# A change to a kernel

A Trainium2 kernel in Tile. Each change is traced through the code before it is run; then its result is given, and at the end why.

## The inputs

From the reference program:

~~~python
D_MODEL = 1024
BATCH = 1
SEQ = 1024
DEPTH = 1
GDN_HEADS = 4
GDN_HEAD_DIM = 128
GDN_WIDTH = GDN_HEADS * GDN_HEAD_DIM
ATT_HEADS = 4
ATT_HEAD_DIM = 128
ATT_WIDTH = ATT_HEADS * ATT_HEAD_DIM
CONV_WIDTH = 4
GDN_CHUNK = 64
DILATED_PATTERNS = ((128, 1), (512, 4), (2048, 16))
ATT_BLOCK = 128
ROPE_THETA = 500000.0
ROPE_DIMS = ATT_HEAD_DIM // 4
IN_SPLITS = (3 * GDN_WIDTH,
             4 * GDN_WIDTH,
             4 * GDN_WIDTH + GDN_HEADS,
             4 * GDN_WIDTH + 2 * GDN_HEADS,
             4 * GDN_WIDTH + 2 * GDN_HEADS + ATT_WIDTH,
             4 * GDN_WIDTH + 2 * GDN_HEADS + 2 * ATT_WIDTH)
IN_COLS = 4 * GDN_WIDTH + 2 * GDN_HEADS + 3 * ATT_WIDTH
N_GROUPS = 4
EXPERTS_PER_GROUP = 8
N_EXPERTS = N_GROUPS * EXPERTS_PER_GROUP
TOP_K_IN_GROUP = 2
EXPERT_FF = 512
MOE_BLOCK = 128
DEEPNORM_ALPHA = (2.0 * DEPTH) ** 0.25
DEEPNORM_BETA = (8.0 * DEPTH) ** -0.25
LN_EPS = 1e-5
RMS_EPS = 1e-6
F32 = jnp.float32
~~~

The reference program's inputs, by name, type and shape:

~~~text
x: float32 [1, 1024, 1024]
c: float32 [1, 1024]
positions: int32 [1, 1024]
w_ada: float32 [1, 1024, 6144]
b_ada: float32 [1, 6144]
w_in: float32 [1, 1024, 3592]
conv_w: float32 [1, 4, 1536]
a_log: float32 [1, 4]
dt_bias: float32 [1, 4]
gdn_norm_w: float32 [1, 128]
attn_norm_w: float32 [1, 128]
w_o: float32 [1, 1024, 1024]
ln1_g: float32 [1, 1024]
ln1_b: float32 [1, 1024]
w_router_group: float32 [1, 1024, 4]
b_router_group: float32 [1, 4]
w_router_expert: float32 [1, 1024, 32]
b_router_expert: float32 [1, 32]
w_gate: float32 [1, 32, 1024, 512]
w_up: float32 [1, 32, 1024, 512]
w_down: float32 [1, 32, 512, 1024]
ln2_g: float32 [1, 1024]
ln2_b: float32 [1, 1024]
~~~

## The kernel

This version passes the check below. Parts that the changes do not touch are left out, as marked.

~~~python
import math
import numpy as np
import concourse.bass as bass
import concourse.tile as tile
from concourse import mybir
from concourse.bass_types import dram_disjoint_views
F32 = mybir.dt.float32
F32R = mybir.dt.float32r
BF = mybir.dt.bfloat16
I32 = mybir.dt.int32
U32 = mybir.dt.uint32
AF = mybir.ActivationFunctionType
OP = mybir.AluOpType
AX = mybir.AxisListType
PSUM = bass.MemoryType.PSUM
DRAM = bass.MemoryType.DRAM
P = 128
D = 1024
S = 1024
NT = S // P
KD = D // P
# ... lines 22 to 24 left out
FF = 512
NE = 32
NG = 4
EG = 8
LN_EPS = 1e-5
# ... lines 30 to 34 left out
def const_tables():
# ... lines 36 to 38 left out
    c["ident"] = np.eye(P, dtype=f)
# ... lines 40 to 49 left out
    c["identc"] = np.tile(np.eye(32, dtype=f), (4, 1))
    u = np.arange(1024)
    dist = i[:, None] - (u[None, :] - 896)
    mult = ((dist <= 128).astype(int) + ((dist % 4 == 0) & (dist <= 512)) + (dist % 16 == 0))
# ... lines 54 to 67 left out
    pc[:, 0] = i
    pc[:, 1] = i // 32 + BIG
    pc[0:NE, 3] = CAPS
    pc[0:NE, 4] = BASES
    for k in range(2):
        pc[:, 8 + NT * k:8 + NT * (k + 1)] = 4.0 * (k * S + np.arange(NT)[None, :] * P + i[:, None]) - BIG
    c["pcol"] = pc
    return c
CAP_BLOCKS = [11, 9, 8, 6, 3, 3] + [2] * 11 + [1] * 12 + [3, 2, 2]
TE = 4
E0 = 4
NA = 3
BT_ = 32
BIG = 1048576.0
CAPS = [BT_ * b for b in CAP_BLOCKS]
BASES = [BT_ * sum(CAP_BLOCKS[:r]) for r in range(NE)]
NB = sum(CAP_BLOCKS)
NSLOT = NB * BT_
# ... lines 86 to 94 stand in the diff
    main = np.concatenate([c[n] for n in CONST_ORDER], 1).astype(np.float32)
    return {"k_main": np.ascontiguousarray(main), "k_amask": c["amask"]}
def const_slices():
    c = const_tables()
    o, out = 0, {}
    for n in CONST_ORDER:
        w = c[n].shape[1]
        out[n] = (o, w)
        o += w
    return out, o
def bc(ap, n):
    return ap.to_broadcast(n)
def build(nc, tc, I, out):
    V, A, G, T, SY = nc.vector, nc.scalar, nc.gpsimd, nc.tensor, nc.sync
    def mm(o, l, r, start=True, stop=True):
        return T.matmul(o, l, r, start=start, stop=stop)
    from contextlib import ExitStack
    es = ExitStack()
    with es:
        cp = es.enter_context(tc.tile_pool(name="cp", bufs=1))
        dp = es.enter_context(tc.tile_pool(name="dp", bufs=1, space=DRAM))
        sl, cw = const_slices()
        kc = cp.tile([P, cw], F32, name="kc")
        SY.dma_start(kc, I["k_main"])
        K = {n: kc[:, o:o + w] for n, (o, w) in sl.items()}
        ident = K["ident"]
# ... lines 121 to 125 left out
        mixd = dp.tile([8, P, S], F32, name="mixd")
        modd = dp.tile([4, D], F32, name="modd")
        h2d = dp.tile([S, D], F32, name="h2d")
        x1d = dp.tile([S, D], F32, name="x1d")
        y2d = nc.dram_tensor("y2d", [2 * S, D], F32)[:, :]
        p1 = ExitStack()
        hps = ExitStack()
        hp = hps.enter_context(tc.tile_pool(name="hp", bufs=1, side="right"))
        hhi = hp.tile([P, KD, S], F32R, name="hhi")
        rc = p1.enter_context(tc.tile_pool(name="rc", bufs=1))
        w_in = I["w_in"][0].rearrange("(k p) n -> p k n", p=P)
        wp = hps.enter_context(tc.tile_pool(name="wp", bufs=2, side="right"))
        def load_raw(col):
            raw = wp.tile([P, KD, P], F32, name="wraw", bufs=WR)
            SY.dma_start(raw, w_in[:, :, col:col + P])
            return raw
        def load_ada(n):
            i, k = divmod(n, KD)
            raw = adp.tile([P, D], F32, name="araw", bufs=2)
            SY.dma_start(raw, I["w_ada"][0, k * P:(k + 1) * P, 1024 * (2 + i):1024 * (3 + i)])
            return raw
        sc = cp.tile([P, KD], F32, name="sc")
        a0 = ExitStack()
        ap_ = a0.enter_context(tc.tile_pool(name="ap_", bufs=2))
        pas = ExitStack()
        pa = pas.enter_context(tc.tile_pool(name="pa", bufs=2, space=PSUM))
        c8 = ap_.tile([KD, P], F32, name="c8", bufs=1)
        A.dma_start(c8, I["c"][0].rearrange("(k p) -> k p", p=P))
        xt = []
        def load_x(t):
            x_ = ap_.tile([P, D], F32, name="x_", bufs=NT)
            SY.dma_start(x_, I["x"][0, t * P:(t + 1) * P, :])
            xt.append(x_)
# ... lines 159 to 161 left out
        for k in range(KD):
            w = ap_.tile([P, 2048], F32, name="wad", bufs=KD - 1)
            SY.dma_start(w, I["w_ada"][0, k * P:(k + 1) * P, 0:2048])
            wad.append(w)
# ... lines 166 to 170 left out
        for j in range(4):
            A.dma_start(badb[32 * j:32 * j + 32, :],
                        I["b_ada"][0:1, j * 512:(j + 1) * 512].to_broadcast([32, 512]))
        hst, hlo = {}, {}
        def x_cols(hf, pool, tag):
            for k in range(KD):
                px = pool.tile([P, 4, P], F32, name=tag, bufs=3)
                for t in range(4):
                    T.transpose(px[:, t, :], xt[hf * 4 + t][:, k * P:(k + 1) * P], ident)
# ... lines 180 to 183 left out
        T.transpose(pc8, c8, ident[0:KD, 0:KD])
        csig = ap_.tile([P, KD], F32, name="csig", bufs=1)
        A.activation(csig, pc8, AF.Tanh, scale=0.5)
        V.tensor_scalar(csig, csig, 0.5, 0.5, op0=OP.mult, op1=OP.add)
        V.tensor_tensor(sc, csig, pc8, op=OP.mult)
        def ada_group(ps, ws):
            for k in range(KD):
                for j in range(4):
                    mm(ps[32 * j:32 * j + 32, :], sc[:, k:k + 1].to_broadcast([P, 32]), ws[k][:, j * 512:(j + 1) * 512],
# ... lines 193 to 196 left out
        V.tensor_tensor(rows, pmod, badb, op=OP.add)
        pcol = pa.tile([P, 4, P], F32, name="pcol", bufs=1)
        for j in range(4):
            T.transpose(pcol[:, j, :], rows[:, j * P:(j + 1) * P], ident)
# ... lines 201 to 205 left out
        for hf in range(2):
            if hf == 1:
                pas.close()
                pps = ExitStack()
                pp = pps.enter_context(tc.tile_pool(name="pp", bufs=2, space=PSUM))
                x_cols(1, pp, "pg")
            for k in range(KD):
                sl_ = slice(hf * 512, hf * 512 + 512)
                A.activation(hhi[:, k, sl_], hst[k, hf], AF.Identity, bias=mcol[:, k:k + 1], scale=s1[:, k:k + 1])
# ... lines 215 to 217 left out
                (G if k % 2 else V).tensor_tensor(hlo[k, hf], ht, hhi[:, k, sl_].bitcast(F32), op=OP.subtract)
        a0.close()
        GEN, CH = 3, 3
        def split_w(raw):
# ... lines 222 to 224 left out
            G.tensor_tensor(lo, raw, hi.bitcast(F32), op=OP.subtract)
# ... lines 226 to 229 left out
        def ada_step(n):
            i, k = divmod(n, KD)
            c0 = 1024 * (2 + i)
            raw = adas.pop(n)
            if k == 0:
                state["acc"] = adp.tile([P, D], F32, name="acc", bufs=1)
# ... lines 236 to 238 left out
            if k == KD - 1:
# ... lines 240 to 243 left out
                for j in range(4):
                    A.dma_start(acc[32 * j:32 * j + 32, 0:256],
                                I["b_ada"][0:1, c0 + j * 256:c0 + (j + 1) * 256].to_broadcast([32, 256]))
                V.tensor_tensor(acc[:, 256:512], acc[:, 0:256], pm, op=OP.add)
                A.dma_start(modd[i].rearrange("(r c) -> r c", c=256), acc[0:P:32, 256:512])
        def proj_gen(i):
            name, col, fin = tasks[i]
            hi, lo = ws.pop(i)
            for hf in range(2):
                ps = pp.tile([P, 512], F32, name="pj", bufs=2)
                sl_ = slice(hf * 512, hf * 512 + 512)
                for k in range(KD):
                    if hf == 1 and k == 0:
                        if i + 1 in raws:
                            ws[i + 1] = split_w(raws.pop(i + 1))
                    n = 3 * k
                    for a_, b_ in ((hi, hhi[:, k, sl_]), (hi, hlo[k, hf]), (lo, hhi[:, k, sl_])):
                        mm(ps, a_[:, k, :], b_, start=(n == 0), stop=(n == 3 * KD - 1))
                        n += 1
                    if k == KD - 1:
                        g_ = fin(hf, ps)
                        next(g_)
                        post.append(g_)
# ... lines 267 to 269 left out
        def step_post():
            if post:
                try:
                    next(post[0])
                except StopIteration:
                    post.pop(0)
        def fill(n=1):
            for _ in range(n):
# ... lines 278 to 285 left out
                if state["gen"] is None:
                    if i not in ws:
                        ws[i] = split_w(raws.pop(i))
# ... lines 289 to 295 left out
        def need(name):
            while name not in done:
                assert state["i"] <= state["lim"], name
# ... lines 299 to 309 left out
        gp = gps.enter_context(tc.tile_pool(name="gp", bufs=1))
# ... lines 311 to 332 left out
        V.tensor_tensor(ang, ang, nr, op=OP.add)
# ... lines 334 to 340 left out
        bds = gp.tile([P, 512], F32, name="sq")
        V.memset(bds, 0.0)
        for hf in range(2):
# ... lines 344 to 354 left out
        for hf in range(2):
# ... lines 356 to 360 left out
        V.tensor_scalar(beta, beta, 0.5, 0.5, op0=OP.mult, op1=OP.add)
# ... lines 362 to 395 left out
        V.tensor_tensor(ed, gt, gc, op=OP.subtract)
# ... lines 397 to 411 left out
        def rsqrt(o, x, tag, power=-0.5):
            e = pio2[:, 0:1] if power < 0 else pio2[:, 1:2]
            G.tensor_tensor(o, x, e.to_broadcast(list(x.shape)), op=OP.pow)
# ... lines 415 to 452 left out
        def a_fin(h, i, sc_):
            def fin(hf, ps):
                pool, nb = apool[h]
# ... lines 456 to 476 left out
        def gdn_head(h, prev):
# ... lines 478 to 485 left out
            for hf in range(2):
# ... lines 487 to 495 left out
                sq = gp.tile([P, 4, P], F32, name="sq", bufs=1)
# ... lines 497 to 516 left out
                sq = gp.tile([P, 4, P], F32, name="sq", bufs=1)
# ... lines 518 to 563 left out
            V.tensor_tensor(Uc, K["identc"][:, None, :].to_broadcast([P, NT, 32]), BL, op=OP.subtract)
# ... lines 565 to 625 left out
            W2 = gp.tile([P, 4, P], F32, name="sq", bufs=1).rearrange("p a b -> p (a b)")
# ... lines 627 to 670 left out
            def finish():
# ... lines 672 to 679 left out
                for hf in range(2):
                    p = pch4()
                    for u in range(4):
                        T.transpose(p[:, u, :], o_sb[:, 4 * hf + u, :], ident)
# ... lines 684 to 693 left out
        def attn_head(h, akq, avf, prev, extra):
            for i in range(2):
                x_ = akq[0:32, i, :]
                sh = bp.tile([P, S], F32, name="sc_", bufs=4)[0:32]
                t1 = bp.tile([P, S], F32, name="sc_", bufs=4)[0:32]
                V.stream_shuffle(sh, x_, [(q + 16) % 32 for q in range(32)])
                G.tensor_tensor(t1, x_, cosT, op=OP.mult)
# ... lines 701 to 703 left out
            for hf in range(2):
                p = pg()
                for u in range(4):
                    t = 4 * hf + u
                    T.transpose(p[:, u, :], avf[:, t * P:(t + 1) * P], ident)
# ... lines 709 to 711 left out
            def score(qb):
                w = (qb + 1) * P
                sc_ = bp.tile([P, S], F32, name="sc_", bufs=4)
                pcs = [(0, min(w, 512))] + ([(512, w)] if w > 512 else [])
                for i, (c0, c1) in enumerate(pcs):
                    ps = pg().rearrange("p a b -> p (a b)")
                    mm(ps[:, 0:c1 - c0], akq[:, 1, qb * P:(qb + 1) * P], akq[:, 0, c0:c1])
                    m0 = 896 - qb * P
                    V.tensor_tensor_reduce(sc_[:, c0:c1], ps[:, 0:c1 - c0], amask[:, m0 + c0:m0 + c1], 1.0,
# ... lines 721 to 724 left out
                A.activation(sc_[:, 0:w], sc_[:, 0:w], AF.Exp, bias=sm[:, 1, qb, 0:1],
                             accum_out=sm[:, 2, qb, 0:1])
                return sc_
            def value(qb, sc_):
                PT = bp.tile([P, NT, P], F32, name="PT", bufs=2)
                for b0 in range(0, qb + 1, 4):
                    b1 = min(b0 + 4, qb + 1)
                    p = pg()
                    for b_ in range(b0, b1):
                        T.transpose(p[:, b_ - b0, :], sc_[:, b_ * P:(b_ + 1) * P], ident)
# ... lines 735 to 740 left out
                for b_ in range(qb + 1):
                    mm(po, PT[:, b_, :], vtk[:, b_, :], start=(b_ == 0), stop=(b_ == qb))
                V.tensor_copy(ob[:, qb, :], po)
                oq = bp.tile([P, P], F32, name="oq", bufs=1)
                A.activation(oq, po, AF.Square, accum_out=sm[:, 3, qb, 0:1])
            def finish(hf):
# ... lines 747 to 751 left out
                rsqrt(sm[:, 3, cs, 1], sm[:, 3, cs, 0], "ra")
                V.tensor_tensor(ob[:, cs], ob[:, cs], sm[:, 3, cs, 1:2].to_broadcast([P, 4, P]), op=OP.mult)
                yield
                p = pg()
                for u in range(4):
                    T.transpose(p[:, u, :], ob[:, 4 * hf + u, :], ident)
                pf = p.rearrange("p a b -> p (a b)")
                hs = slice(512 * hf, 512 * hf + 512)
                if h < H - 1:
                    mx = bp.tile([P, 512], F32, name="mxb", bufs=2)
                    A.mul(mx, pf, nw[:, 1:2])
                    A.dma_start(mixd[4 + h][:, hs], mx)
                else:
                    A.mul(mh7[:, hs], pf, nw[:, 1:2])
# ... lines 766 to 770 left out
            for i in range(NT + LA):
# ... lines 772 to 779 left out
                if i >= LA:
                    value(NT - 1 - (i - LA), scs.pop(i - LA))
# ... lines 782 to 787 left out
        gps.close()
        bps = ExitStack()
        bp = bps.enter_context(tc.tile_pool(name="bp", bufs=1, reuse_waits="tile"))
        adp = hps.enter_context(tc.tile_pool(name="adp", bufs=1, side="right"))
        amask = bp.tile([P, S], F32, name="amask")
        SY.dma_start(amask, I["k_amask"])
        wos = ExitStack()
# ... lines 795 to 797 left out
        def load_m(t):
            mraws[t] = mpl.tile([P, KD - 1, P], F32, name="mraw", bufs=1)
            SY.dma_start(mraws[t], mixd[0:KD - 1, :, t * P:(t + 1) * P].rearrange("h p s -> p h s"))
# ... lines 801 to 805 left out
        def wo_gen(t):
            ts = slice(t * P, (t + 1) * P)
            for hf in range(2):
                sl_ = slice(512 * hf, 512 * hf + 512)
                po = wpo[t, hf] = pp.tile([P, 512], F32, name="pj", bufs=2)
                for k in range(KD):
# ... lines 812 to 817 left out
                    for n, (a_, b_) in enumerate(m_):
                        mm(po, a_, b_[:, sl_], start=(k == 0 and n == 0), stop=(k == KD - 1 and n == 2))
                    yield
        def row(tile_, src):
            SY.dma_start(tile_, src.to_broadcast([P, D]))
            return tile_
        lc = {}
        def ln_step(i):
            if i == 1:
                for n_, src in (("G2", modd[2:3, :]), ("l1b", I["ln1_b"]), ("l1g", I["ln1_g"]), ("B2", modd[1:2, :])):
                    lc[n_] = row(lcp.tile([P, D], F32, name=n_), src)
# ... lines 829 to 834 left out
            if i == 9:
                lc["g1r"] = row(wop.tile([P, D], F32, name="wo", bufs=KD + 1), modd[0:1, :])
            if i == LCI[2]:
                A.mul(lc["l1g"], lc["l1g"], ALPHA)
                A.mul(lc["l1b"], lc["l1b"], ALPHA)
        LCI = [7, 8, 9]
        def w_o_step(i):
            ln_step(i)
            if i == 0:
                for k in range(KD):
                    worw[k] = (bp2.tile([P, D], F32, name="wob", bufs=1) if k < 1 else
                               wop.tile([P, D], F32, name="wo", bufs=KD + 1))
                    SY.dma_start(worw[k], I["w_o"][0, k * P:(k + 1) * P, :])
            if i == 4:
                load_m(TORD[0])
            for k in range(WOS[i], WOS[i + 1]) if i < 8 else ():
                {"A": A.copy, "G": G.tensor_copy, "V": V.tensor_copy}[WOH[k]](wohi[:, k, :], worw[k])
                wolo[k] = wop.tile([P, D], F32R, name="wo", bufs=KD + 1)
                (G if WOL[k] == "G" else V).tensor_tensor(wolo[k], worw[k], wohi[:, k, :].bitcast(F32), op=OP.subtract)
# ... lines 854 to 857 left out
        def ada_steps(i):
            for _ in range(ADAN[i]):
# ... lines 860 to 871 left out
        for h in range(H):
# ... lines 873 to 875 left out
            if h == H - 1:
                while state["i"] < len(tasks):
                    fill()
                hps.close()
                wop = wos.enter_context(tc.tile_pool(name="wop", bufs=1, side="right", reuse_waits="tile"))
                wohi = wop.tile([P, KD, D], F32R, name="wohi")
                wolo = {}
                mpl = wos.enter_context(tc.tile_pool(name="mpl", bufs=1, side="right", reuse_waits="tile"))
                bp2 = bps.enter_context(tc.tile_pool(name="bp2", bufs=1, reuse_waits="tile"))
                lcp = wos.enter_context(tc.tile_pool(name="lcp", bufs=1, side="right", reuse_waits="tile"))
                mh7 = mpl.tile([P, S], F32R, name="mh7")
                ml7 = mpl.tile([P, S], F32R, name="ml7")
            prev = attn_head(h, tl_["akq", h], tl_["av", h], prev, w_o_step if h == H - 1 else ada_steps)
        next(prev)
        while state["extra"]:
            fill()
        next(prev)
        bps.close()
        p1.close()
        mp = es.enter_context(tc.tile_pool(name="mp", bufs=1))
# ... lines 896 to 901 stand in the diff
        for q in range(4):
            A.dma_start(g2t[32 * q:32 * q + 32, :],
                        modd[3:4, 256 * q:256 * q + 256].to_broadcast([32, 256]))
        V.tensor_scalar(g2t, g2t, 1.0, None, op0=OP.add)
        lt = mp.tile([P, NT, 36], F32, name="lt")
        onesb = mp.tile([P, P], BF, name="onesb")
        V.memset(onesb, 1.0)
        eide = mp.tile([1, NE], I32, name="eide")
        eidp = mp.tile([1, NE], I32, name="eidp")
        prede = mp.tile([P, 2, NE], F32, name="prede")
        predc = mp.tile([NE, 2], F32, name="predc")
        mes = ExitStack()
        wqa = mes.enter_context(tc.tile_pool(name="wqa", bufs=1, reuse_waits="tile"))
        wpools = {}
        slots, wts, regs = {}, {}, {}
        def load_gu(i, slot, reg):
            wgu = wpools["wgu%d" % slot].tile([P, 2 * KD * FF], F32, name="wgu%d" % slot)
            SY.dma_start(wgu, I["k_wgu"][bass.ds(reg, 1)].rearrange("o p x -> p (o x)"))
            slots[i], wts[i], regs[i] = [slot], [wgu], reg
        def load_d(i, slot):
            wd = wpools["wd%d" % slot].tile([P, 4 * D], F32, name="wd%d" % slot)
            SY.dma_start(wd, I["k_wd"][bass.ds(regs[i], 1)].rearrange("o p x -> p (o x)"))
            slots[i].append(slot)
            wts[i].append(wd)
        def eid_reg(tile_, j):
            return SY.value_load(tile_[0:1, j:j + 1], min_val=0, max_val=NE - 1)
        wpools["wgu0"] = wpools["wd0"] = wqa
        chs = ExitStack()
        chp = chs.enter_context(tc.tile_pool(name="chp", bufs=1))
# ... lines 931 to 937 left out
        V.tensor_copy(striub, K["striu"])
        def choose(t, before, ps):
# ... lines 940 to 948 left out
            pick(lg, NG, K["wdesc"][:, 0:4], mg[:, t:t + 1], ohg)
            V.tensor_scalar(ohg, ohg, -1.0, 1.0e30, op0=OP.add, op1=OP.mult)
            lem = chp.tile([P, NE], F32, name="lem", bufs=2)
            V.tensor_tensor(lem.rearrange("p (g e) -> p g e", g=NG), le.rearrange("p (g e) -> p g e", g=NG),
                            ohg[:, :, None].to_broadcast([P, NG, EG]), op=OP.add)
            wd_ = K["wdesc"][:, 4:36]
# ... lines 955 to 958 left out
            if before is None:
# ... lines 960 to 962 left out
        def places(t, before, ps):
            p_ = ps()[:, 0:NE]
            mm(p_, striub, Mb[:, t], stop=before is None)
            if before is not None:
                mm(p_, onesb, Mc[:, before], start=False)
            V.tensor_copy(pos[:, t], p_)
        def ranks(tl, ps, kr, kc):
            cmp_ = tl([NE, NE])
            V.tensor_scalar(cmp_, kr[0:NE], kc, None, op0=OP.is_equal)
            V.tensor_tensor(cmp_, cmp_, K["striu"][0:NE, 0:NE], op=OP.mult)
            V.scalar_tensor_tensor(cmp_, kr[0:NE], kc, cmp_, op0=OP.is_lt, op1=OP.add)
            prb = ps()
            mm(prb[:, 0:NE], ones[0:NE, :], cmp_)
            prc = ps()
            mm(prc[0:NE, 0:1], cmp_, ones[0:NE, 0:1])
            return prb[:, 0:NE], prc[0:NE, 0:1]
        def by_rank(tl, ps, rcol, dst):
            RH = tl([NE, NE])
            V.tensor_scalar(RH, K["iota"][0:NE, 0:NE], rcol, None, op0=OP.is_equal)
            per = ps()
            mm(per[0:NE, 0:NE], K["pcol"][0:NE, 0:1].to_broadcast([NE, NE]), RH)
            V.tensor_copy(dst, per[0:1, 0:NE])
        def counts(tl, ps, Mt):
            pcb = ps()
# ... lines 987 to 989 left out
            pcc = ps()
# ... lines 991 to 994 left out
        lps = ExitStack()
        lp = lps.enter_context(tc.tile_pool(name="lp", bufs=1, reuse_waits="tile"))
        xrs = {}
        def load_x1(t):
            xrs[t] = lp.tile([P, D], F32, name="xr", bufs=1)
            SY.dma_start(xrs[t], I["x"][0, t * P:(t + 1) * P, :])
        load_x1(TORD[0])
        wr = lp.tile([P, KD, 64], F32, name="wr")
        G.memset(wr, 0.0)
        A.dma_start(wr[:, :, 0:4], I["w_router_group"][0].rearrange("(k p) n -> p k n", p=P))
        A.dma_start(wr[:, :, 4:36], I["w_router_expert"][0].rearrange("(k p) n -> p k n", p=P))
        brt = lp.tile([P, 36], F32, name="brt")
        A.dma_start(brt[:, 0:4], I["b_router_group"].to_broadcast([P, 4]))
        A.dma_start(brt[:, 4:36], I["b_router_expert"].to_broadcast([P, 32]))
        def stage_a(n):
# ... lines 1010 to 1015 left out
            r_ = lp.tile([P, D], F32, name="r_", bufs=1)
            for _ in g_:
# ... lines 1018 to 1031 left out
            mv = lp.tile([P, 8], F32, name="mv", bufs=2)
            V.bn_aggr(mv[:, 0:2], bst)
            V.tensor_scalar(mv[:, 2:3], mv[:, 1:2], LN_EPS, None, op0=OP.add)
            rsqrt(mv[:, 3:4], mv[:, 2:3], "l1")
            V.scalar_tensor_tensor(mv[:, 4:5], mv[:, 0:1], -1.0, mv[:, 3:4], op0=OP.mult, op1=OP.mult)
            xh = lp.tile([P, D], F32, name="xh", bufs=2)
            A.activation(xh, r_, AF.Identity, bias=mv[:, 4:5], scale=mv[:, 3:4])
            h2 = lp.tile([P, D], F32, name="h2", bufs=2)
            V.tensor_tensor(r_, xh, lc["G2"], op=OP.mult)
            V.tensor_tensor(h2, r_, lc["B2"], op=OP.add)
            (SY if n < NT - 1 else A).dma_start(h2d[ts, :], h2)
            G.tensor_tensor(xh, xh, lc["l1g"], op=OP.mult)
            G.tensor_tensor(xh, xh, lc["l1b"], op=OP.add)
            G.dma_start(x1d[ts, :], xh)
            return h2
        def stage_b(n, h2):
            t = TORD[n]
            hT = lp.tile([P, KD, P], F32, name="hT", bufs=2)
            for hf in range(2):
                p = pg()
                for u in range(4):
                    k = 4 * hf + u
                    T.transpose(p[:, u, :], h2[:, k * P:(k + 1) * P], ident)
                A.copy(hT[:, 4 * hf:4 * hf + 4, :], p)
            pl = pch()
            for k in range(KD):
                c_ = 64 * (k % 2)
                mm(pl[c_:c_ + 64, :], wr[:, k, :], hT[:, k, :], start=(k < 2), stop=(k >= KD - 2))
# ... lines 1060 to 1062 left out
            T.transpose(pl2, ltr, ident)
# ... lines 1064 to 1066 left out
        def early(n):
            if n == TE - 1:
                n0 = [0]
                def tle(shape, dt=F32):
                    n0[0] += 1
                    return lp.tile(shape, dt, name="te%d" % n0[0])
# ... lines 1073 to 1077 left out
                for n_ in (lambda i: prede[:, i], lambda i: predc[:, i:i + 1]):
                    V.tensor_scalar(n_(1), n_(0), float(E0), None, op0=OP.is_ge)
                    V.scalar_tensor_tensor(n_(1), n_(0), float(E0 + NA), n_(1), op0=OP.is_lt, op1=OP.mult)
# ... lines 1081 to 1095 left out
        lps.close()
        wos.close()
        pps.close()
        rtk = es.enter_context(tc.tile_pool(name="rtk", bufs=1, side="right"))
        wqb = mes.enter_context(tc.tile_pool(name="wqb", bufs=1, side="right", reuse_waits="tile"))
        wpools["wgu1"] = wpools["wd1"] = wqb
        wqb = mes.enter_context(tc.tile_pool(name="wqb2", bufs=1, side="right", reuse_waits="tile"))
# ... lines 1103 to 1106 left out
        rts = ExitStack()
        rt = rts.enter_context(tc.tile_pool(name="rt", bufs=1, reuse_waits="tile"))
        prs = ExitStack()
        pr = prs.enter_context(tc.tile_pool(name="pr", bufs=1, space=PSUM))
# ... lines 1111 to 1114 left out
        def b3(ap, n):
            return ap[:, :, None].to_broadcast([P, NT, n])
# ... lines 1117 to 1128 left out
        V.tensor_scalar(RHT, prb[0:NE], K["pcol"][0:NE, 0:1], None, op0=OP.is_equal)
# ... lines 1130 to 1132 left out
        mm(pbs[:, 0], K["pcol"][0:NE, 3:4].to_broadcast([NE, P]), RHT)
        mm(pbs[:, 1], K["pcol"][0:NE, 4:5].to_broadcast([NE, P]), RHT)
# ... lines 1135 to 1137 left out
        mm(pcp[0:NE, 0:1], RHT, K["pcol"][0:NE, 3:4])
# ... lines 1139 to 1141 left out
        ovi = tl([NE, 1], I32)
        V.tensor_copy(ovi, ovc[:, 0:1])
        V.tensor_scalar(ovi, ovi, 5, None, op0=OP.arith_shift_right)
        V.tensor_copy(ovc[:, 1:2], ovi)
        pos_ = pr.tile([P, 2, NE], F32, name="pbs", bufs=1)
        mm(pos_[:, 0], ovc[:, 1:2].to_broadcast([NE, P]), K["striu"][0:NE, 0:NE])
        mm(pos_[:, 1], ovc[:, 1:2].to_broadcast([NE, P]), K["triu"][0:NE, 0:NE])
        ovr = rtk.tile([P, 2, NE], F32, name="ovr")
# ... lines 1150 to 1153 left out
        V.tensor_scalar(dlt, ovr[:, 0], 32.0, float(NSLOT), op0=OP.mult, op1=OP.add)
        V.tensor_tensor(dlt, dlt, cbs[:, 0], op=OP.subtract)
        V.tensor_tensor(dlt, dlt, cbs[:, 1], op=OP.subtract)
        bt3 = lambda a_: a_[:, None, :].to_broadcast([P, NT, NE])
        sl3 = tl([P, NT, NE])
        V.tensor_tensor(sl3, pos, bt3(cbs[:, 0]), op=OP.is_ge)
        V.tensor_tensor(sl3, sl3, bt3(dlt), op=OP.mult)
        V.tensor_tensor(sl3, sl3, bt3(cbs[:, 1]), op=OP.add)
        V.tensor_tensor(sl3, sl3, pos, op=OP.add)
        sf = tl([P, 2, NT])
        V.tensor_tensor(oh1, oh1, sl3, op=OP.mult)
        V.tensor_tensor(oh2, oh2, sl3, op=OP.mult)
        V.tensor_reduce(sf[:, 0], oh1, AX.X, OP.add)
        V.tensor_reduce(sf[:, 1], oh2, AX.X, OP.add)
        si_ = tl([P, 2, NT], I32)
        V.tensor_copy(si_, sf)
        bi = tl([P, 2, 2, NT], I32)
        V.tensor_scalar(bi[:, 0], si_, 5, None, op0=OP.arith_shift_right)
        V.tensor_scalar(bi[:, 1], si_, 31, None, op0=OP.bitwise_and)
        bf_ = rtk.tile([P, 2, 2 * NT], F32, name="bf_")
        V.tensor_copy(bf_, bi.rearrange("p a k t -> p a (k t)"))
        se = tl([P, NT, NG])
        V.tensor_tensor(se, lg, b3(mg, NG), op=OP.subtract)
# ... lines 1177 to 1186 left out
        Bh = tl([P, N2, NB])
        V.tensor_tensor(Bh, K["iota"][:, None, 0:NB].to_broadcast([P, N2, NB]),
                        bf_[:, 0, :, None].to_broadcast([P, N2, NB]), op=OP.is_equal)
        Th = rtk.tile([P, 2, N2, 32], F32, name="Th")
        V.tensor_tensor(Th[:, 0], K["iota"][:, None, 0:32].to_broadcast([P, N2, 32]),
                        bf_[:, 1, :, None].to_broadcast([P, N2, 32]), op=OP.is_equal)
        G.tensor_tensor(Th[:, 1], Th[:, 0], gv.rearrange("p k t -> p (k t)")[:, :, None].to_broadcast([P, N2, 32]),
                        op=OP.mult)
        V.tensor_tensor(Th[:, 0], Th[:, 0], K["pcol"][:, 8:24, None].to_broadcast([P, N2, 32]), op=OP.mult)
        ptb = pr.tile([P, 2, 32], F32, name="ptb")
        for a_ in range(N2):
            mm(ptb[0:NB], Bh[:, a_, :], Th[:, :, a_, :], start=(a_ == 0), stop=(a_ == N2 - 1))
        tbs = tl([P, 2, 4, 32])
        for i in range(2):
            V.tensor_copy(tbs[0:NB, i], ptb[0:NB, i, None, :].to_broadcast([NB, 4, 32]))
        pidx = pr.tile([P, 2, NB], F32, name="pidx")
        for i in range(2):
            T.transpose(pidx[:, i, :], tbs[0:NB, i].rearrange("p a b -> p (a b)"), ident[0:NB, 0:NB])
# ... lines 1205 to 1210 stand in the diff
        y2v = [v.rearrange("s (q c) -> (s q) c", c=256) for v in dram_disjoint_views(y2d, NB + 1)]
        def gather_x(pool, idx):
            xg = pool.tile([P, 256], F32, name="xg", bufs=XB)
            G.indirect_dma_start(out=xg, out_offset=None, in_=h2v,
                                 in_offset=bass.IndirectOffsetOnAxis(ap=idx, axis=0),
                                 bounds_check=4 * S - 1, oob_is_err=False)
            return xg
        def scatter_y(b_, idx, yo):
            G.indirect_dma_start(out=y2v[b_], out_offset=bass.IndirectOffsetOnAxis(ap=idx, axis=0), in_=yo,
                                 in_offset=None, bounds_check=8 * S - 1, oob_is_err=False)
        chain = [None]
        def pe(ins):
            if chain[0] is not None:
                tc.add_manual_dep(ins.ins, chain[0].ins.name,
                                  mybir.DependencyInfo(mybir.DependencyClass.NoSync, mybir.DependencyReason.DATA),
                                  reason="order")
            chain[0] = ins
        def block_x(pool, psp, xg):
            px = psp.tile([P, 2, P], F32, name="px", bufs=2)
            for hh in range(2):
                pe(T.transpose(px[:, hh, :], xg[:, hh * P:(hh + 1) * P], ident))
            xT = pool.tile([P, 2, P], F32, name="xT", bufs=3)
            A.copy(xT, px)
            return xT
        def block_gu(pool, psp, xT, wgu):
            wgu = wgu.rearrange("p (k c x) -> p k c x", k=KD, c=4)
            ph = psp.tile([P, 2, P], F32, name="ph", bufs=2)
            for k in range(KD):
                q, hh = divmod(k, 2)
                for c_ in range(4):
                    pe(mm(ph[32 * c_:32 * c_ + 32], xT[:, hh, 32 * q:32 * q + 32], wgu[:, k, c_],
                          start=(k == 0), stop=(k == KD - 1)))
            th = pool.tile([P, P], F32, name="th", bufs=2)
            A.activation(th, ph[:, 0], AF.Silu)
            V.tensor_tensor(th, th, ph[:, 1], op=OP.mult)
            return th
        def block_h(pool, psp, th):
            pt = psp.tile([P, P], F32, name="pt", bufs=2)
            pe(T.transpose(pt, th, ident))
            hT = pool.tile([P, P], F32, name="hT", bufs=2)
            V.tensor_copy(hT, pt)
            return hT
        def block_d(pool, psp, hT, gcol, wd, b_, idx):
            wd = wd.rearrange("p (c d) -> p c d", c=4)
            po = psp.tile([P, 256], F32, name="po", bufs=2)
            for c_ in range(4):
                for n_ in range(4):
                    pe(mm(po[32 * n_:32 * n_ + 32], hT[:, 32 * c_:32 * c_ + 32], wd[:, c_, n_ * 256:(n_ + 1) * 256],
# ... lines 1259 to 1267 stand in the diff
        wpools["wgu3"] = wqc
        xes = ExitStack()
        xp_ = xes.enter_context(tc.tile_pool(name="xp_", bufs=2))
        pm_ = xes.enter_context(tc.tile_pool(name="pm_", bufs=1, space=PSUM))
        b0s = [b_ // BT_ for b_ in BASES]
        ngu = nd = NA
        fgu, fd = list(range(NA, 4)), list(range(NA, 3))
        left = [CAP_BLOCKS[r] for r in ORDER]
        blocks = []
        for i in SEQ:
            blocks.append((i, b0s[ORDER[i]] + CAP_BLOCKS[ORDER[i]] - left[i]))
            left[i] -= 1
        last = {i: n for n, (i, b_) in enumerate(blocks)}
        xgs, xTs, hTs = {}, {}, {}
        nb = len(blocks)
        def ring(slot):
# ... lines 1284 to 1290 stand in the diff
                xgs[n] = gather_x(xp_, idxt[:, b_:b_ + 1])
# ... lines 1292 to 1302 stand in the diff
            chain[0] = None
            with tc.For_i(0, nov, 1):
                bh = xp_.tile([P, N2], F32, name="bh", bufs=1)
                V.tensor_scalar(bh, bf_[:, 0], ctr, None, op0=OP.is_equal)
                pc_ = pm_.tile([P, 2], F32, name="px", bufs=2)
                for i in range(2):
                    for q in range(4):
                        for a_ in range(N2):
                            mm(pc_[32 * q:32 * q + 32, i:i + 1], Th[:, i, a_, :], bh[:, a_:a_ + 1],
                               start=(a_ == 0), stop=(a_ == N2 - 1))
                ic = xp_.tile([P, 4], I32, name="ic", bufs=1)
                gcl = xp_.tile([P, 4], F32, name="gcl", bufs=1)
                V.tensor_scalar(ic[:, 0:1], pc_[:, 0:1], K["pcol"][:, 1:2], None, op0=OP.add)
                V.tensor_scalar(ic[:, 1:2], ic[:, 0:1], ~(4 * S), None, op0=OP.bitwise_and)
                V.tensor_copy(gcl[:, 0:1], pc_[:, 1:2])
                V.tensor_scalar(gcl[:, 1:2], ctr, float(-NB), None, op0=OP.add)
                el = xp_.tile([P, NE], F32, name="el", bufs=1)
# ... lines 1320 to 1344 stand in the diff
                if fd and nd < ngu and not (gu_ok and ngu <= nd):
                    load_d(nd, fd.pop(0))
                    nd += 1
                elif gu_ok:
                    load_gu(ngu, fgu.pop(0), eid_reg(eidi, ORDER[ngu]))
                    ngu += 1
                else:
                    break
# ... lines 1353 to 1420 stand in the diff
        "b_router_expert", "ln2_g", "ln2_b"]
def expert_arrays(w_gate, w_up, w_down):
    g, u = (np.asarray(w)[0].reshape(NE, KD, P, 4, P) for w in (w_gate, w_up))
    gu = np.stack([g, u], 4).transpose(0, 2, 1, 3, 4, 5).reshape(NE, P, 2 * KD * FF)
    d = np.asarray(w_down)[0].reshape(NE, 4, P, D).transpose(0, 2, 1, 3).reshape(NE, P, 4 * D)
    return {"k_wgu": np.ascontiguousarray(gu), "k_wd": np.ascontiguousarray(d)}
def kernel(**inputs):
    import concourse.bacc as bacc
    from concourse.bass_utils import run_bass_kernel_spmd
    nc = bacc.Bacc("TRN2", target_bir_lowering=False, num_devices=1)
    arrays, aps = {}, {}
    data = {n: np.ascontiguousarray(inputs[n]) for n in _INS}
    data.update(const_arrays())
    data.update(expert_arrays(inputs["w_gate"], inputs["w_up"], inputs["w_down"]))
    for n, a in data.items():
        arrays["in_" + n] = a
        aps[n] = nc.dram_tensor("in_" + n, a.shape, mybir.dt.from_np(a.dtype), kind="ExternalInput").ap()
    out = nc.dram_tensor("out_0", (1, S, D), F32, kind="ExternalOutput").ap()
# ... lines 1439 to 1442 left out
~~~

## The check

Each version is built for the chip and then run in the instruction-level simulator with its race detector on. The run must end, and the outputs must be finite and agree with the reference within bounds. A version can fail by a data race, a semaphore race, a deadlock, NaN or inf, wrong values, a read of memory that it has not written, or a refusal by the build. The simulator fills memory that was never written with NaN and refuses most reads of bytes that still belong to an earlier tile. Tile gives a tile its slot at its first write; tiles of one tag take their slots in the order in which the code first writes them, while other ready work may be reordered; a deadlock over slots is found when the kernel is built. The race detector takes semaphore waits and drains, with what follows from them, as order. Queue order serves between TensorE's matmuls and transposes, except in the row-tile case below; on another engine it does not order a compute instruction's write after an earlier compute instruction's read, whatever the distance. It also counts as data races, when nothing orders them, two engines on one PSUM bank and 32-partition quadrant, reads included; two matmuls from different row tiles of one tiling mode into one bank and quadrant; and two Pool instructions in which different Q7 cores both read or both write the same 16 partitions, the cores being counted from each operand's start partition. A wait on an engine's compute instruction covers its earlier compute instructions. Most reads of SBUF or PSUM bytes last written under another tensor's name are refused, padding included.

## Change 1, to the kernel above

~~~diff
--- before.py
+++ after.py
@@ -86,9 +86,10 @@
 NOVF = 2 * S // BT_ + NE
 ORDER = [29, 30, 31, 11, 3, 8, 7, 9, 25, 19, 22, 4, 2, 27, 14, 1, 5, 13, 18, 10, 21, 15, 0, 6, 16, 28, 17,
          12, 20, 26, 23, 24]
-SEQ = [1, 1, 2, 2, 3, 3, 0, 0, 0, 5, 5, 4, 6, 6, 4, 7, 7, 4, 8, 4, 9, 4, 4, 10, 11, 11, 11, 12, 12, 12, 13,
-       12, 12, 14, 14, 12, 12, 12, 15, 16, 16, 16, 17, 17, 15, 18, 15, 19, 19, 15, 20, 15, 15, 21, 21, 15,
-       15, 15, 22, 23, 23, 22, 24, 24, 22, 25, 22, 26, 22, 22, 27, 27, 22, 28, 22, 29, 22, 22, 22, 30, 31]
+SEQ = [1, 1, 2, 2, 3, 3, 0, 0, 0, 5, 5, 4, 6, 6, 4, 7, 7, 4, 8, 4, 9, 4, 4, 10, 11, 11, 11, 12, 12, 12, 13, 12,
+       12, 14, 14, 12, 12, 12, 15, 16, 16, 16, 17, 17, 15, 18, 15, 19, 19, 15, 20, 15, 15, 21, 21, 15, 15, 15, 22,
+       23, 23, 22, 24, 24, 25, 22, 26, 27, 27, 22, 28, 29, 22, 22, 30, 31, 22, 22, 22, 22, 22]
+LATE = 5
 CONST_ORDER = ["ident", "triu", "striu", "gmask", "lmask", "identc", "freq", "wdesc", "iota", "pcol"]
 def const_arrays():
     c = const_tables()
@@ -896,6 +897,7 @@
         idxt = mp.tile([P, NB], I32, name="idxt")
         gat = mp.tile([P, NB], F32, name="gat")
         sct = mp.tile([P, NB], I32, name="sct")
+        sco = mp.tile([P, NB], I32, name="sco")
         eidi = mp.tile([1, NE], I32, name="eidi")
         novi = mp.tile([1, 1], I32, name="novi")
         g2t = mp.tile([P, 256], F32, name="g2t")
@@ -1205,6 +1207,9 @@
         V.tensor_scalar(sct, pidx[:, 0], K["pcol"][:, 1:2], None, op0=OP.add)
         V.tensor_scalar(idxt, sct, ~(4 * S), None, op0=OP.bitwise_and)
         V.tensor_copy(gat, pidx[:, 1])
+        V.tensor_scalar(sco, sct, 4 * S, None, op0=OP.bitwise_and)
+        V.scalar_tensor_tensor(sco, sco, -2.0, sct, op0=OP.mult, op1=OP.add)
+        V.tensor_scalar(sco, sco, float(4 * S), None, op0=OP.add)
         by_rank(tl, prt, rcol, eidp)
         prs.close()
         h2v = h2d.rearrange("s (q c) -> (s q) c", c=256)
@@ -1259,9 +1264,11 @@
                           start=(c_ == 0), stop=(c_ == 3)))
             yo = pool.tile([P, 256], F32, name="yo", bufs=YB)
             V.scalar_tensor_tensor(yo, po, gcol, g2t, op0=OP.mult, op1=OP.mult)
-            scatter_y(b_, idx, yo)
+            if b_ is not None:
+                scatter_y(b_, idx, yo)
+            return yo
         nov = nc.values_load(novi[0:1, 0:1], min_val=0, max_val=NOVF)
-        XB, YB = 6, 7
+        XB, YB = 6, 6
         rts.close()
         chs.close()
         wqc = mes.enter_context(tc.tile_pool(name="wqc", bufs=1, side="right", reuse_waits="tile"))
@@ -1284,7 +1291,6 @@
             return wpools["wgu%d" % slot].tile([P, 2 * KD * FF], F32, name="wgu%d" % slot)
         def ring_d(slot):
             return wpools["wd%d" % slot].tile([P, 4 * D], F32, name="wd%d" % slot)
-        xall = lnb = None
         def gx(n):
             if n < nb:
                 b_ = blocks[n][1]
@@ -1292,11 +1298,14 @@
         def bx(n):
             if n < nb:
                 xTs[n] = block_x(xp_, pm_, xgs.pop(n))
+        n0 = nb - LATE
+        assert len({i for i, b_ in blocks[n0:]}) == 1
         def down(n):
             i, b_ = blocks[n]
-            block_d(xp_, pm_, hTs.pop(n), gat[:, b_:b_ + 1], wts[i][1], b_, sct[:, b_:b_ + 1])
+            yo = block_d(xp_, pm_, hTs.pop(n), gat[:, b_:b_ + 1], wts[i][1], b_ if n < n0 else None, sct[:, b_:b_ + 1])
             if last[i] == n:
                 fd.append(slots[i][1])
+            return yo
         wgv = I["k_wgu"].rearrange("e p x -> (e p) x")
         wdv = I["k_wd"].rearrange("e p x -> (e p) x")
         def overflow():
@@ -1320,25 +1329,89 @@
                 V.tensor_scalar(el, oend, gcl[:, 1:2], None, op0=OP.is_le)
                 V.tensor_reduce(gcl[:, 2:3], el, AX.X, OP.add)
                 V.scalar_tensor_tensor(ic[:, 2:3], gcl[:, 2:3], 128.0, K["pcol"][:, 0:1], op0=OP.mult, op1=OP.add)
-                wgu, wd = ring(fgu[0]), ring_d(fd[0])
-                for w_, v_ in ((wgu, wgv), (wd, wdv)):
+                wgu = ring(fgu[0])
+                def fetch(w_, v_):
                     G.indirect_dma_start(out=w_, out_offset=None, in_=v_,
                                          in_offset=bass.IndirectOffsetOnAxis(ap=ic[:, 2:3], axis=0))
+                fetch(wgu, wgv)
                 xT = block_x(xp_, pm_, gather_x(xp_, ic[:, 1:2]))
-                block_d(xp_, pm_, block_h(xp_, pm_, block_gu(xp_, pm_, xT, wgu)), gcl[:, 0:1], wd, NB, ic[:, 0:1])
+                hT = block_h(xp_, pm_, block_gu(xp_, pm_, xT, wgu))
+                fetch(wgu[:, 0:4 * D], wdv)
+                block_d(xp_, pm_, hT, gcl[:, 0:1], wgu[:, 0:4 * D], NB, ic[:, 0:1])
                 chain[0] = None
                 V.tensor_scalar(ctr, ctr, 1.0, None, op0=OP.add)
         ctr = rtk.tile([P, 1], F32, name="ctr")
         V.memset(ctr, float(NB))
         for n in range(XB):
-            G.memset(xp_.tile([P, 256], F32, name="xg", bufs=XB), 0.0)
+            xz = xp_.tile([P, 256], F32, name="xg", bufs=XB)
+            G.memset(xz, 0.0)
         for n in range(XB - 1):
             gx(n)
+        for i, b_ in blocks[n0:]:
+            scatter_y(b_, sct[:, b_:b_ + 1], xz)
         z0 = xp_.tile([1, NE], I32, name="z0", bufs=1)
         V.tensor_scalar(z0, xgs[1][0:1, 0:NE].bitcast(I32), 0, None, op0=OP.bitwise_and)
         V.tensor_tensor(eidi, eidp, z0, op=OP.bitwise_or)
+        overflow()
         for n in range(2):
             bx(n)
+        late_b = [b_ for i, b_ in blocks[n0:]]
+        x1v = x1d.rearrange("s (q c) -> (s q) c", c=256)
+        y2a = y2d.rearrange("s (q c) -> (s q) c", c=256)
+        ov = [v.rearrange("s (q c) -> (s q) c", c=256) for v in dram_disjoint_views(out[0], LATE)]
+        fsum = rtk.tile([P, 4, BT_], F32, name="fsum")
+        V.tensor_copy(fsum, K["identc"][:, None, :].to_broadcast([P, 4, BT_]))
+        fsum = fsum.rearrange("p a b -> p (a b)")
+        fm = rtk.tile([P, LATE, 8], F32, name="fm")
+        def late_sum(n, yo):
+            j = n - n0
+            V.tensor_tensor_reduce(fx[:, 2 + j], yo, fx[:, 2 + j], 1.0, 0.0, OP.add, OP.add, fm[:, j, 0:1])
+        def late_mean(j):
+            p = pm_.tile([P, P], F32, name="pt", bufs=2)
+            pe(mm(p[:, 0:1], fsum, fm[:, j, 0:1]))
+            V.tensor_scalar(fm[:, j, 1:2], p[:, 0:1], -1.0 / D, None, op0=OP.mult)
+            A.activation(fy[:, LATE + j], fx[:, 2 + j], AF.Square, bias=fm[:, j, 1:2], accum_out=fm[:, j, 2:3])
+        def late_norm(j):
+            p = pm_.tile([P, P], F32, name="pt", bufs=2)
+            pe(mm(p[:, 0:1], fsum, fm[:, j, 2:3]))
+            V.tensor_scalar(fm[:, j, 3:4], p[:, 0:1], 1.0 / D, LN_EPS, op0=OP.mult, op1=OP.add)
+            rsqrt(fm[:, j, 4:5], fm[:, j, 3:4], "l2")
+            z = fx[:, 2 + j]
+            V.scalar_tensor_tensor(z, z, fm[:, j, 1:2], fx[:, 0], op0=OP.add, op1=OP.mult)
+            V.scalar_tensor_tensor(z, z, fm[:, j, 4:5], fx[:, 1], op0=OP.mult, op1=OP.add)
+        PSCALE = (1, 4, 6)
+        PADD = (0, 2, 3, 5, 7)
+        MT = (0, 0, 1, 2, 2)
+        y2r = y2d.rearrange("(k t p) d -> t p k d", k=2, p=P)
+        mvs, yall = {}, []
+        todo = list(range(NT + 1))
+        def combine(t):
+            xa = xall[:, t]
+            ya, yb = (yall[t // 4][:, t % 4, k] for k in range(2))
+            (G if t in PADD else V).tensor_tensor(ya, ya, yb, op=OP.add)
+            mv = mvs[t] = rtk.tile([P, 8], F32, name="mv", bufs=4)
+            V.tensor_tensor_reduce(xa, ya, xa, 1.0, 0.0, OP.add, OP.add, mv[:, 0:1])
+            V.tensor_scalar(mv[:, 1:2], mv[:, 0:1], -1.0 / D, None, op0=OP.mult)
+            A.activation(yb, xa, AF.Square, bias=mv[:, 1:2], accum_out=mv[:, 2:3])
+        def norm(t):
+            xa, mv = xall[:, t], mvs.pop(t)
+            V.tensor_scalar(mv[:, 3:4], mv[:, 2:3], 1.0 / D, LN_EPS, op0=OP.mult, op1=OP.add)
+            rsqrt(mv[:, 4:5], mv[:, 3:4], "l2")
+            V.scalar_tensor_tensor(xa, xa, mv[:, 1:2], lnb[:, 0], op0=OP.add, op1=OP.mult)
+            if t in PSCALE:
+                A.mul(xa, xa, mv[:, 4:5])
+                G.tensor_tensor(xa, xa, lnb[:, 1], op=OP.add)
+            else:
+                V.scalar_tensor_tensor(xa, xa, mv[:, 4:5], lnb[:, 1], op0=OP.mult, op1=OP.add)
+            SY.dma_start(out[0, t * P:(t + 1) * P, :], xa)
+        def main(k):
+            for _ in range(min(k, len(todo))):
+                t = todo.pop(0)
+                if t < NT:
+                    combine(t)
+                if t:
+                    norm(t - 1)
+        xall = lnb = fx = None
         for n, (i, b_) in enumerate(blocks):
             while True:
                 gu_ok = fgu and ngu < NE and ngu <= nd + 1
@@ -1353,68 +1426,57 @@
             if nd == NE and fgu and xall is None:
                 xall = ring(fgu.pop(0)).rearrange("p (t d) -> p t d", d=D)
                 SY.dma_start(xall, x1d.rearrange("(t p) d -> p t d", p=P))
-            if nd == NE and fd and lnb is None:
-                lnb = ring_d(fd.pop(0)).rearrange("p (t d) -> p t d", d=D)
+            if nd == NE and fd and fx is None:
+                w_ = ring_d(fd.pop(0))
+                lnb = w_[:, 0:2 * D].rearrange("p (t d) -> p t d", d=D)
+                fx = w_[:, 2 * D:4 * D].rearrange("p (j c) -> p j c", c=256)
+                V.memset(fx[:, 2:2 + LATE], 0.0)
                 for j, n_ in enumerate(("ln2_g", "ln2_b")):
                     SY.dma_start(lnb[:, j], I[n_].to_broadcast([P, D]))
-            if n == nb - 1:
-                down(n - 1)
-                overflow()
+                    for q in range(4):
+                        A.dma_start(fx[32 * q:32 * q + 32, j], I[n_][:, 256 * q:256 * q + 256].to_broadcast([32, 256]))
+                for j, lb in enumerate(late_b):
+                    G.indirect_dma_start(out=fx[:, 2 + j], out_offset=None, in_=x1v,
+                                         in_offset=bass.IndirectOffsetOnAxis(ap=idxt[:, lb:lb + 1], axis=0),
+                                         bounds_check=4 * S - 1, oob_is_err=False)
             gx(n + XB - 1)
             th = block_gu(xp_, pm_, xTs.pop(n), wts[i][0])
             if last[i] == n:
                 fgu.append(slots[i][0])
-            if 0 < n < nb - 1:
-                down(n - 1)
+            if n:
+                yo = down(n - 1)
+                if n - 1 >= n0:
+                    late_sum(n - 1, yo)
+            if n == n0:
+                for h in range(2):
+                    yall.append(ring(fgu.pop(0)).rearrange("p (t k d) -> p t k d", t=4, k=2))
+                for t in range(NT):
+                    SY.dma_start(yall[t // 4][:, t % 4], y2r[t])
+                fy = ring_d(fd.pop(0)).rearrange("p (j c) -> p j c", c=256)
+                V.memset(fy[:, 0:LATE], 0.0)
+                for j, lb in enumerate(late_b):
+                    G.indirect_dma_start(out=fy[:, j], out_offset=None, in_=y2a,
+                                         in_offset=bass.IndirectOffsetOnAxis(ap=sco[:, lb:lb + 1], axis=0),
+                                         bounds_check=8 * S - 1, oob_is_err=False)
+                for j in range(LATE):
+                    G.tensor_tensor(fx[:, 2 + j], fx[:, 2 + j], fy[:, j], op=OP.add)
             hTs[n] = block_h(xp_, pm_, th)
             bx(n + 2)
-        down(nb - 1)
+            if n - 1 >= n0:
+                late_mean(n - 1 - n0)
+            if n - 2 >= n0:
+                late_norm(n - 2 - n0)
+            if n >= n0:
+                main(MT[n - n0])
+        late_sum(nb - 1, down(nb - 1))
+        late_mean(LATE - 1)
+        late_norm(LATE - 2)
+        late_norm(LATE - 1)
+        main(NT + 1)
+        for j, lb in enumerate(late_b):
+            G.indirect_dma_start(out=ov[j], out_offset=bass.IndirectOffsetOnAxis(ap=idxt[:, lb:lb + 1], axis=0),
+                                 in_=fx[:, 2 + j], in_offset=None, bounds_check=4 * S - 1, oob_is_err=False)
         xes.close()
-        fps = ExitStack()
-        fp = fps.enter_context(tc.tile_pool(name="fp", bufs=1, reuse_waits="tile"))
-        pf_ = fps.enter_context(tc.tile_pool(name="pf_", bufs=1, space=PSUM))
-        yall = [ring(fgu[j]).rearrange("p (t k d) -> p t k d", t=4, k=2) for j in range(2)]
-        PSCALE = (1, 3, 5, 6)
-        PADD = (2, 5)
-        y2r = y2d.rearrange("(k t p) d -> t p k d", k=2, p=P)
-        for t in range(NT):
-            SY.dma_start(yall[t // 4][:, t % 4], y2r[t])
-        def combine(t):
-            ya, yb = (yall[t // 4][:, t % 4, k] for k in range(2))
-            if t in PADD:
-                G.tensor_tensor(ya, ya, yb, op=OP.add)
-                ps = ya
-            else:
-                ps = pf_.tile([P, D], F32, name="ps", bufs=4)
-                for hf in range(2):
-                    for k, y_ in enumerate((ya, yb)):
-                        mm(ps[:, 512 * hf:512 * hf + 512], ident, y_[:, 512 * hf:512 * hf + 512], start=(k == 0),
-                           stop=(k == 1))
-            xa = xall[:, t]
-            mv = fp.tile([P, 8], F32, name="mv", bufs=4)
-            V.tensor_tensor_reduce(xa, ps, xa, 1.0, 0.0, OP.add, OP.add, mv[:, 0:1])
-            V.tensor_scalar(mv[:, 1:2], mv[:, 0:1], -1.0 / D, None, op0=OP.mult)
-            sq = fp.tile([P, D], F32, name="sq", bufs=2)
-            A.activation(sq, xa, AF.Square, bias=mv[:, 1:2], accum_out=mv[:, 2:3])
-            return mv
-        def norm(t, mv):
-            xa = xall[:, t]
-            V.tensor_scalar(mv[:, 3:4], mv[:, 2:3], 1.0 / D, LN_EPS, op0=OP.mult, op1=OP.add)
-            rsqrt(mv[:, 4:5], mv[:, 3:4], "l2")
-            V.scalar_tensor_tensor(xa, xa, mv[:, 1:2], lnb[:, 0], op0=OP.add, op1=OP.mult)
-            if t in PSCALE:
-                A.mul(xa, xa, mv[:, 4:5])
-                G.tensor_tensor(xa, xa, lnb[:, 1], op=OP.add)
-            else:
-                V.scalar_tensor_tensor(xa, xa, mv[:, 4:5], lnb[:, 1], op0=OP.mult, op1=OP.add)
-            SY.dma_start(out[0, t * P:(t + 1) * P, :], xa)
-        mvs = {}
-        for t in range(NT + 1):
-            if t < NT:
-                mvs[t] = combine(t)
-            if t:
-                norm(t - 1, mvs.pop(t - 1))
-        fps.close()
         mes.close()
 _INS = ["x", "c", "positions", "w_ada", "b_ada", "w_in", "conv_w", "a_log", "dt_bias", "gdn_norm_w",
         "attn_norm_w", "w_o", "ln1_g", "ln1_b", "w_router_group", "b_router_group", "w_router_expert",
~~~

### Trace

1. Hunks, in order.
- `SEQ` is reordered so the last five entries are 22; `LATE = 5`.
- New I32 tile `sco` [P, NB] in `mp`.
- Three VectorE ops build `sco` from `sct`.
- `block_d` scatters only if `b_ is not None` and returns `yo`; tag `yo` goes from 7 to 6 slots.
- `xall = lnb = None` moves; `n0 = nb - LATE`; `down` skips the scatter for late blocks.
- `overflow` fetches `wd` into `wgu[:, 0:4 * D]`.
- The last `xg` memset tile is named `xz` and scattered to `y2v[b_]` for late blocks; `overflow()` moves before the main loop.
- New `ov`, `fsum`, `fm`, `late_*`; `combine`/`norm` move into the loop; PSUM tag `pt` gets new users; `fx`, `fy`, `lnb`, `yall` use weight rings.
- The final scatter writes `ov[j]`; pools `fp`, `pf_` are removed.

2. Counts. NB = 11+9+8+6+3+3+22+12+7 = 81, so n0 = 76. Index 22 has ORDER[22] = 0, cap 11. The new SEQ holds 22 once at the end of line two, then three times up to `22, 28`, two before 30, five at the end: in line three 22 (after 23, 23), 22 (after 25), 22 (after 27, 27), 22, 22, then five, total 1+3+2+5 = 11. The late blocks are b_ = 6..10 of rank 0, and the assert holds.

3. `sco`. `sct` = 4(kS + token) + q for a filled slot, BIG + q for an empty one. The AND with 4096 gives 4096k; 4096k·(−2) + sct + 4096 gives sct + 4096 for k = 0 and sct − 4096 for k = 1, the token's other row. For an empty slot, 2^20 has bit 12 clear, so the result 1052672 + q exceeds `8 * S - 1` and is skipped; `V.memset(fy[:, 0:LATE], 0.0)` has written those rows. All values are below 2^24, hence exact in the fp32 ALU.

4. Does `xz` live long enough, and does a slot exist for it? The memset loop creates six tiles of tag `xg` with `bufs=XB` = 6: call them m0..m5, `xz` = m5. m0..m4 have no reader and free after their memsets. `for n in range(XB - 1): gx(n)` creates g0..g4, five tiles. While the zero scatters read m5, g0..g4 and m5 hold six slots, which fits. m5 frees after the five `scatter_y` calls, which need only `sct` and m5.

5. Does the moved `overflow()` find an `xg` slot? It calls `gather_x(xp_, ic[:, 1:2])`, a sixth live tile beside g0..g4, since `bx(0)`, `bx(1)` now come after it. The slot of m5 is free once the scatters, written before the loop, finish. Five plus one is six; the tile frees after `block_x` in each trip. Tags `px`, `xT`, `ph`, `th`, `pt`, `hT`, `po`, `yo` have no live tile at that point. `pc_` on `px` (2 slots) is read before `block_x` needs the other. No cycle appears.

6. The overflow weights. `fgu = list(range(NA, 4))` = [3], so `ring(3)` is the slot not yet loaded; `fd` = [] at this point, which explains dropping `ring_d(fd[0])`. The second `fetch` overwrites columns 0:4096 of the tile after `block_gu` read it; it is one tile, so Tile adds the write-after-read wait. A `wdv` row has 4·D = 4096 elements, matching. `z0` reads `xgs[1]` before the loop, still present in the dict.

7. Ring accounting at the end. The tail is n = 72, 73 (22), 74 (30), 75 (31), 76..80 (22); 28 and 29 sit at 70, 71, 27 at 67, 68. Expert 22 holds one wgu and one wd slot throughout. Four wgu slots: 27 frees at 68, letting 30 load at 69; 28 frees at 70, so 31's gu loads by 71; 29 frees at 71. Three wd slots: `down(68)` at n = 69, `down(70)` at 71, `down(71)` at 72 free slots; d29 loads at 70, d30 at 72, d31 at 73, so nd = NE at 73 and `xall` takes 29's slot. Slots of 30 and 31 free at n = 74, 75: two for `yall` at 76. `down(74)` at n = 75 frees a wd slot; at the top of 76 `fx` takes it. `down(75)` in trip 76 appends the slot that `fy` pops. Every pop finds an entry.

8. `fx` is [P, 8, 256], indices up to 6; `fy` is [P, 16, 256], indices up to 9. `fx[:, 2:7]` is memset, gathered from `x1v` with `idxt` (4·token + q), then added to `fy` on GpSimd; both operands start at partition 0 in SBUF. `late_sum(76)` first runs at n = 77, after that add. `fsum[p, m]` = 1 where p ≡ m mod 32 sums the four quarters of a token. `late_mean(j)` precedes `late_norm(j)` for j = 0..4, and each `pt` tile is read at once, so two slots suffice.

9. `y2d` reads at n = 76. Late rows hold zeros from step 4, all other rows come from scatters up to `down(75)`, written before the `yall` loads, or from the overflow. `y2r` and `y2a` name the whole tensor, which overlaps each view. A late token's other expert is a different expert, so its row is real data. `main` runs 0, 0, 1, 2, 2 steps and then the remaining four of nine; `mv` has at most two live tiles of four.

10. Are the writes to `out` ordered? `norm` writes `out[0, t * P:(t + 1) * P, :]` on the SP queue, with wrong values for late tokens. The final `indirect_dma_start(out=ov[j], ...)` on GpSimd must land afterwards. The Trainium skill, "DMA: Bandwidth & Descriptors", says queue placement orders nothing and only a completion wait does. `ov` comes from `dram_disjoint_views(out[0], LATE)`; the definition is not printed. The same pairing, views against the whole tensor, is what orders `y2r` loads after the `y2v` scatters, so the views conflict with the base name and Tile emits that wait, as program order puts the scatters after `main(NT + 1)`. The five scatters target distinct tokens of one expert, with unique indices, empty slots out of bounds.

11. A zero scatter and an overflow scatter use different views; do they hit one row? A (k, token) pair has exactly one slot from `sl3`, so the rows differ. The removed `fp`/`pf_` block leaves the Square scratch in `yb`, written after the add that read it, a dependency inside one tile. Space grows by about 1 KiB and shrinks by one `yo` slot.

12. Weighing. No printed line gives a certain fault. The riskiest new access is the `ov[j]` scatter over rows that `norm` stored, closed by its place after `main(NT + 1)` with Tile's dependency on `out`; next comes slot allocation of `xg` and `ring(3)` across the early `For_i`, closed for `xg` by the count of six and for `ring(3)` by step 6, the slot not yet loaded. The forecast is a pass, with a race on `out` as the leading alternative.

Verdict before the run: it passes the check (chance of passing: 62 in 100).

### Result

The version passed the check. It also gave the right result on a Trainium2 chip.

## Why change 1 passed

A near version produced NaN or inf:

~~~text
NonfiniteError: y2d has 41984 nan elements, 16.015625%
~~~

From that version to this one:

~~~diff
--- before.py
+++ after.py
@@ -1344,7 +1344,10 @@
         V.memset(ctr, float(NB))
         for n in range(XB):
-            G.memset(xp_.tile([P, 256], F32, name="xg", bufs=XB), 0.0)
+            xz = xp_.tile([P, 256], F32, name="xg", bufs=XB)
+            G.memset(xz, 0.0)
         for n in range(XB - 1):
             gx(n)
+        for i, b_ in blocks[n0:]:
+            scatter_y(b_, sct[:, b_:b_ + 1], xz)
         z0 = xp_.tile([1, NE], I32, name="z0", bufs=1)
         V.tensor_scalar(z0, xgs[1][0:1, 0:NE].bitcast(I32), 0, None, op0=OP.bitwise_and)
~~~

The easiest break is `y2d`. `down` passes `b_ if n < n0 else None`, so blocks 76 to 80 never scatter their result, yet at `n == n0` the loads `SY.dma_start(yall[t // 4][:, t % 4], y2r[t])` read every row of `y2d`. The loop `scatter_y(b_, sct[:, b_:b_ + 1], xz)` over `blocks[n0:]` writes zeros from the memset tile `xz` to exactly those rows first. The rule is the check's: memory never written holds NaN, so every row a load covers needs a writer.

The near version lacks that loop. Its message fits: 41984 is 16.015625% of 262144 = 128 × 2 × 1024, the size of one `y2r[t]`, and 41984 = 41 rows of 1024. The message names no instruction; the reader is likely one such load, with 41 late rows among its 256. The kernel before the change scattered every block before these loads.

`combine` and `norm` keep each token in its own partition, and the final scatter to `ov[j]` overwrites the late tokens' rows, so the stale rows would likely not reach `out` on a chip (not run).

The trace in hindsight. The forecast was right. Step 9 decided it: "Late rows hold zeros from step 4", the very rows the near version left NaN. Step 12 ranked the `ov[j]` scatter riskiest and did not name this read. Steps 9 and 10 rested on a guess about the unprinted `dram_disjoint_views`; step 7 took the initial ring slots from partly left-out lines, though its counts (nd = NE at 73, `fx` and `fy` at 76) recompute. The pass settles the open doubts for the check: no race on `out`, and no slot deadlock for `xg` or `ring(3)` across the early `For_i`. The separate chip run gave the right result.

To carry over. When a change drops or defers some scatters into a DRAM scratch tensor that is later loaded whole, list the rows that lose their writer and find the line that fills them before the load, even if their results are overwritten later.
